# A change to a kernel

A Trainium2 kernel in raw Bass. Each change is traced through the code before it is run; then its result is given, and at the end why.

## The inputs

From the reference program:

~~~python
D_MODEL = 1024
BATCH = 1
SEQ = 256
DEPTH = 1
D_FF = 2816
F_GROUPS = 4
F_GROUP_CH = 128
F_WIDTH = F_GROUPS * F_GROUP_CH
DA_HEADS = 4
DA_HEAD_DIM = 64
DA_V_DIM = 2 * DA_HEAD_DIM
QK_WIDTH = DA_HEADS * 2 * DA_HEAD_DIM
V_WIDTH = DA_HEADS * DA_V_DIM
GATE_WIDTH = 2 * D_MODEL
IN_WIDTH = F_WIDTH + 2 * QK_WIDTH + V_WIDTH + GATE_WIDTH
REL_BUCKETS = 32
REL_MAX_DIST = 128
Q_BLOCK = 128
NORM_EPS = 1e-6
SUBLN_EPS = 1e-5
DEPTH_2 = 2
CHUNK = 64
N_A_LAYERS = DEPTH_2 // 2
N_B_LAYERS = DEPTH_2 - N_A_LAYERS
A_WIDTH = 2 * D_MODEL
A_GROUP_LEN = 128
A_HEAD_CH = 128
A_HEADS = A_WIDTH // A_HEAD_CH
B_HEAD_DIM = 64
B_HEADS = D_MODEL // B_HEAD_DIM
B_WIDTH = B_HEADS * B_HEAD_DIM
B_PREV_CHUNKS = 8
B_BAND = (B_PREV_CHUNKS + 1) * CHUNK
B_LEFT_PAD = B_PREV_CHUNKS * CHUNK
REL_CLIP = 256
N_REL = 2 * REL_CLIP + 1
EPS = 1e-6
NEG_INF = -1e30
_drawn_inputs = setup_inputs
def setup_inputs(seed=0):
    out = dict(first_inputs(seed))
    for name, value in second_inputs(seed + 1).items():
        if name != "x":
            out[name + "_2"] = value
    return out
def setup_inputs(seed=0):
    import zlib
    import numpy as np
    out = dict(_drawn_inputs(seed))
    spreads = {}
    factors = {'ffn1_norm': 4.879,
     'mix_norm': 2.947,
     'lambda_k1': 8.0,
     'lambda_q2': 8.0,
     'subln_g': 7.006,
     'ffn2_norm': 6.946,
     'a_norm_g_2': 3.753,
     'a_ln_g_2': 8.0,
     'a_ln_b_2': 8.0,
     'kv_norm_g_2': 8.0,
     'b_norm_g_2': 8.0,
     'final_norm_g_2': 2.843}
    for name, (base, spread) in spreads.items():
        noise = np.random.default_rng([zlib.crc32(name.encode()), seed]).standard_normal(out[name].shape)
        drawn = base * np.exp(spread * noise) if base else spread * noise
        out[name] = __import__('jax').numpy.asarray(drawn.astype(out[name].dtype))
    for name, factor in factors.items():
        out[name] = (out[name] * factor).astype(out[name].dtype)
    return out
~~~

## The kernel

This version passes the check below. Parts that the changes do not touch are left out, as marked.

~~~python
import itertools
from contextlib import ExitStack
import numpy as np
import concourse.bass as bass
from concourse import mybir
from concourse.alu_op_type import AluOpType as ALU
P = 128
TOK = 256
NT = TOK // P
D = 1024
KD = D // P
BC = 256
FF = 2816
NF = FF // BC
HEADS1, VDIM1, DH = 4, 128, 64
HEADS2 = 16
AW = 2048
CHUNK = 64
# ... lines 19 to 23 left out
BUCKETS = list(range(15, -1, -1)) + list(range(17, 32))
# ... lines 25 to 35 left out
for _i in range(NF):
    BLOCKS += [("ffn2", "gate", _i), ("ffn2", "up", _i)] + [("ffn2", "down", _i - 1)] * (_i > 0)
BLOCKS += [("ffn2", "down", NF - 1)]
# ... lines 39 to 45 left out
NTH = {b: n for n, b in enumerate(BLOCKS)}
# ... lines 47 to 50 left out
for _n, _b in enumerate(BLOCKS):
    _of_slot[_n % NRAW] += 32 if _b[1] == "yab" else 16
    LANDED.append(_of_slot[_n % NRAW])
H0 = {"ffn1": 0, "gates": 11, "ffn2": 15, "gmlp": 26, "chunk": 34}
ACT_B0 = {"gates": 0, "gmlp": 4}
PAIR0 = {"mixin": 1, "ffn2": 2, "vgate": 3, "chunk": 7, "chunk2": 8}
WIDE1 = range(2, 10)
WIDE = [("ffn1", k, i) for i in WIDE1 for k in ("gate", "up")] + [("ffn1", "gate", NF - 1)]
WIDE += [("mixin", k, 0) for k in ("q", "k", "uf")] + [("mixin", k, 1) for k in ("q", "k", "uf")]
WIDE += [("gates", k, i) for i in range(4) for k in ("ga", "gb")]
# ... lines 61 to 67 stand in the diff
RS_COL = {("norm", g, t): (32 + 2 * g + t, 1) for g in (0, 1) for t in range(NT)}
RS_COL |= {("head", 0): (74, 4), ("head", 1): (74, 4)}
RS_COL |= {("norm", 2, t): (36 + t, 1) for t in range(NT)}
RS_COL |= {(what, t): (c + t, 1) for t in range(NT) for what, c in (("first", 104), ("pair", 106))}
# ... lines 72 to 80 left out
SEMS = {
    "hi": "hi parts of weight blocks", "lo": "lo parts of weight blocks", "used": "weight blocks multiplied",
    "x_in00": "x of token tile 0 loaded, its first half", "x_in01": "its second half",
    "x_in10": "x of token tile 1 loaded, its first half", "x_in11": "its second half",
    "first0": "first half of weight block 0 loaded", "first1": "first half of weight block 1 loaded",
    "xf0": "x^T of token tile 0 times the first gain, first half", "xf1": "its second half",
    "xf2": "that of token tile 1, first half", "xf3": "its second half",
    "gc_ps": "first gain by features in a bank", "gc": "and in SBUF", "rb": "powers of the first norm along columns",
    "hi_first": "hi part of the first half of block 1",
    "const_in": "lambda vectors, subln gain and DFT matrices loaded",
    "gain0": "norm gains loaded into GAIN[0]", "gain1": "norm gains loaded into GAIN[1]",
    "ident": "identity (2 steps)", "half": "the exponent -1/2",
    "pair0": "pairs of blocks multiplied for token tile 0", "pair_silu": "first gate of the second layer, tile 0",
    "pair_h": "and its h",
    "acc_end": "banks of ACC that TensorE has ended (3 a phase; the last one, at the end its last half, counts in used)",
    "end_gain": "halves of the last gain in banks", "end_xg": "last norm: a half row of X times the gain",
    "end_row": "and times the power", "end_q": "quarters of the last half row", "end_var": "all but the last quarter row in its variance",
    "res": "half rows of X that took ACC", "ssq": "half rows squared", "var": "variances for GpSimd",
    "rsqrt": "powers by GpSimd", "xn": "half rows normalised", "xt_ps": "banks of transposed rows",
    "xt_hi": "their hi parts", "xt_lo": "their lo parts", "out_done": "output stored",
    "silu": "first gate (bank G) -> SA", "silu_first": "token tile 0 of the very first one", "h_first": "and of its h", "h_half": "first half of the last h of the first layer", "act_b": "second gate (bank U) -> SB", "h": "h in SBUF",
    "wide": "wide blocks half multiplied", "u_half": "last u block half multiplied", "wide_r": "right halves of their banks -> SBUF",
    "wide_sum": "left halves added to them (2 a block)",
    "last_u": "second gate, first half of the last block of a phase", "last_h": "its h", "last_hh": "hi part", "last_hl": "lo part",
    "f_h": "first half of the last h of the second layer", "f_hh": "its hi part", "f_hl": "its lo part",
    "a_ms": "mixed tokens times silu(z)",
    "g_half": "first half of the last attention branch", "g_o": "it gated", "g_h": "its h", "g_hh": "hi part", "g_hl": "lo part",
    "warm": "tables loaded ahead", "hh": "hi part of h", "hl": "lo part of h", "hT": "h of token-major blocks transposed",
    "yab_f": "Fourier half of a yab block multiplied", "gated_f": "Fourier branch gated", "gated_o": "attention branch gated",
    "bias_pos": "positions, bucket table and steps loaded", "bias_rel": "steps of bias_prepare",
    "bias_sign": "ScalarE's signs of key - query - step", "bias_prod": "its products of them with head 3's rises",
    "bias_dve": "VectorE's sums (3 heads a step)", "bias_acc": "GpSimd's additions for head 3",
    "bias_out": "heads 0 and 1 -> SBUF",
    "lam": "VectorE's steps of lambda", "lam_act": "exponentials of lambda",
    "m_q": "Q -> SBUF", "m_v": "V -> SBUF", "m_uf": "Fourier input -> SBUF",
    "m_s": "score banks", "m_add": "bias added", "m_max": "row maxima", "m_neg": "negated maxima",
    "m_exp": "exponentials", "m_rcp": "1 / row sums", "m_c2": "lambda / row sum", "m_t2": "second softmax scaled",
    "m_attn": "attention rows", "m_pT_ps": "attention transposed", "m_pT": "and in SBUF", "m_pv": "attention * V",
    "m_on": "o -> SBUF", "m_sq": "o squared", "m_ssq": "sums of o squared", "m_onn": "o normalised (4 a step)",
    "m_oT": "o transposed", "m_oT_hi": "its hi part", "m_oT_lo": "its lo part",
    "m_t1_ps": "half of the channel DFT", "m_t1a": "token tile 0 of all of it in SBUF (3)", "m_t1b": "token tile 1 (3)",
    "m_ft_ps": "half of the token DFT, cosine and sine part", "m_ft_cos": "all of the cosine part in SBUF (2)",
# ... lines 123 to 132 stand in the diff
    "b_neg": "negated maxima (2)", "b_exp": "exponentials (8)", "b_rcp": "1 / row sums", "b_p": "rows times them (2)",
    "b_pT_ps": "probabilities transposed (3)", "b_pTa": "banks G, U of them in SBUF (2)", "b_pTb": "bank R",
    "b_pv": "(probabilities * V)^T", "b_sz": "silu(z)",
}
def build(nc, T, out):
# ... lines 138 to 140 left out
    with ctx:
        KB = 1024
        cursor = [-(-nc.sbuf_base // 64) * 64]
        def at(name, cols, dt, offset):
            return nc.alloc_sbuf_tensor_at(name, [P, cols], dt, offset=offset)
# ... lines 146 to 149 left out
        def sb(name, cols, dt=f32):
            return at(name, cols, dt, region(4 * cols))
# ... lines 152 to 157 left out
        HH_LAST, HL_LAST = at("h_hi_last", 512, f32r, xn1), at("h_lo_last", 512, f32r, xn1 + 2 * KB)
# ... lines 159 to 164 left out
        OSQ = at("o_squared", 512, f32, cursor[0] - 2 * KB)
        IDENT = sb("ident", P)
        ST = sb("stats", 112)
        HALF = sb("minus_half", 4)
        r0 = region(16 * KB)
        XK_ALL = at("xTk", 2 * KD * TOK, f32r, r0)
        XK = [XK_ALL[:, c * KD * TOK:(c + 1) * KD * TOK] for c in range(2)]
        FT = [at("fourierT_hi", 4 * TOK, f32r, r0), at("fourierT_lo", 4 * TOK, f32r, r0 + 4 * KB)]
        OT = [at("attnT_hi", 4 * TOK, f32r, r0 + 8 * KB), at("attnT_lo", 4 * TOK, f32r, r0 + 12 * KB)]
        VG = at("v_gelu", NT * AW, f32, r0)
        a0 = region(44 * KB)
        B1 = at("bias1", HEADS1 * NT * TOK, f32, a0)
        QT1, KT1 = at("qT1", 512, f32, a0 + 8 * KB), at("kT1", 512, f32, a0 + 10 * KB)
        V1 = [at("v1a", 512, f32, a0 + 12 * KB), at("v1b", 512, f32, a0 + 14 * KB)]
        UF = at("ufT", 512, f32, a0 + 16 * KB)
        CC = at("dft_ch", 2 * NCH, f32, a0 + 18 * KB + 512)
        CS = at("dft_tok", NT * TOK, f32, a0 + 20 * KB)
        PT1 = [at("attnT_a", 512, f32, a0 + 23 * KB), at("attnT_b", 512, f32, a0 + 25 * KB)]
        SUBG = at("subln", VDIM1, f32, a0 + 27 * KB)
        LQ = at("lambda_in", 4 * DH, f32, a0 + 27 * KB + 512)
        REL = at("rel", NT * TOK, f32, a0 + 29 * KB)
        FTS = REL
        BTMP = at("bias_step", 2 * 512, f32, a0 + 31 * KB)
        PROD = [BTMP[:, b * 512:(b + 1) * 512] for b in range(2)]
        XTF, XTN = at("xT_first", NT * D, f32, r0 + 8 * KB), at("xT_normed", NT * D, f32, r0)
        SGN = [at(f"bias_sign{b}", 512, f32, r0 + b * 2 * KB) for b in range(4)]
        BASE = at("bias_base", HEADS1, f32, a0 + 43 * KB + 512)
        STAB = at("step_table", NSTEP * 5, f32, a0 + 39 * KB)
# ... lines 193 to 201 stand in the diff
        WG, WU = at("wide_gate", 512, f32, a0 + 20 * KB), at("wide_up", 512, f32, a0 + 22 * KB)
        HB = at("bias2", HEADS2 * TOK, f32, a0)
        PTB = at("probsT", 4 * 3 * P, f32, a0 + 16 * KB)
        V2 = [at(f"v2_{b}", 512, f32, a0 + (22 + 2 * b if b < 3 else 36) * KB) for b in range(4)]
        HH2 = [at(f"h_hi_c{b}", 512, f32r, a0 + (28 + 2 * b) * KB) for b in range(2)]
        HL2 = [at(f"h_lo_c{b}", 512, f32r, a0 + (32 + 2 * b) * KB) for b in range(2)]
        KT2, QT2 = SB, GAIN[0][:, 0:512]
        G, U, M, R = [ctx.enter_context(nc.psum_tensor(n, [P, 512], f32)) for n in ("pG", "pU", "pM", "pR")]
# ... lines 210 to 212 left out
        S = {n: ctx.enter_context(nc.semaphore("s_" + n)) for n in SEMS}
        full = [ctx.enter_context(nc.semaphore(f"s_full{s}")) for s in range(NRAW)]
        def v3(ap, a):
            return ap.rearrange("p (a c) -> p a c", a=a)
# ... lines 217 to 222 left out
        w_in, a_in, w_kv, w_qz = T["w_in"][0], T["a_w_in_2"][0], T["w_kv_2"], T["b_w_qz_2"][0]
        COLS = {("ffn1", "gate"): (T["ffn1_wg"][0], 0), ("ffn1", "up"): (T["ffn1_wu"][0], 0),
                ("ffn2", "gate"): (T["ffn2_wg"][0], 0), ("ffn2", "up"): (T["ffn2_wu"][0], 0),
# ... lines 226 to 230 left out
        ROWS = {("ffn1", "down"): T["ffn1_wd"][0], ("gates", "wout"): T["w_out"][0], ("ffn2", "down"): T["ffn2_wd"][0],
                ("gmlp", "aout"): T["a_w_out_2"][0], ("chunk", "bout"): T["b_w_out_2"][0]}
        def load_block(sp, n):
# ... lines 234 to 239 left out
            if kind == "yab":
                dst = v3(RAW[s][:, :], KD)
                sp.dma_start(dst[:, 0:4, :], cols_of(T["w_fourier_out"][0], i)).then_inc(full[s], 16)
                sp.dma_start(dst[:, 4:8, :], cols_of(T["w_attn_out"][0], i)).then_inc(full[s], 16)
# ... lines 244 to 249 left out
        def load_half(sp, n, half):
            w, j = COLS[BLOCKS[n][:2]]
            rows = slice(4 * half, 4 * half + 4)
            sp.dma_start(v3(RAW[n][:, :], KD)[:, rows, :], cols_of(w, j + BLOCKS[n][2])[:, rows, :]).then_inc(
                full[n] if half else S[f"first{n}"], 16)
        def hi_half(act, half):
            act.wait_ge(*((full[1], LANDED[1]) if half else (S["first1"], 16)))
            c = slice(half * KD * BC // 2, (half + 1) * KD * BC // 2)
            op = act.activation(HI[1][:, c], RAW[1][:, c], ACT.Copy)
# ... lines 259 to 268 left out
        def hi(act, n):
            if n < NB:
# ... lines 271 to 273 left out
                act.activation(HI[n % NHL][:, :], RAW[n % NRAW][:, :], ACT.Copy).then_inc(S["hi"], 1)
# ... lines 275 to 291 left out
        def load_x(engine, t, c):
            engine.dma_start(X[:, t * D + c * 512:t * D + (c + 1) * 512],
                             T["x"][0, t * P:(t + 1) * P, c * 512:(c + 1) * 512]).then_inc(S[f"x_in{t}{c}"], 16)
        def load_gain_first(engine):
            engine.dma_start(G8, T[GAINS[0]][0].rearrange("(k p) -> k p", p=P)).then_inc(S["gain0"], 16)
        def load_gain(sp, n):
# ... lines 298 to 301 left out
            sp.dma_start(GAIN[n % 2][:, :], w.partition_broadcast(P)).then_inc(S[f"gain{n % 2}"], 16)
        def to_features(pe, n, bank, x, k0=0, nk=KD, half_way=0, other=None, first_half=None, other_free=None):
# ... lines 304 to 319 left out
        def wide_to_features(pe, b, banks, free, x=None):
# ... lines 321 to 333 left out
        def summed(b, f):
            return S["wide_sum"], 2 * NTHW[b] + f + 1
        def to_tokens(pe, n, bank, x, tiles=range(NT), half_way=0, ks=range(KD)):
# ... lines 337 to 347 left out
        def pair_to_tokens(pe, n, bank, x, t, half_way=0, ks=range(KD)):
# ... lines 349 to 359 left out
        CONTRACT = {"ffn1": "down", "gates": "wout", "ffn2": "down", "gmlp": "aout", "chunk": "bout"}
        COUNT = {"ffn1": NF, "gates": 4, "ffn2": NF, "gmlp": 8, "chunk": 4}
# ... lines 362 to 365 left out
        def contract_part(pe, ph, i, t, halves=(0, 1), rs=range(2)):
# ... lines 367 to 369 left out
            for r in rs:
                hh, hl = (h[:, r * TOK + t * P:r * TOK + (t + 1) * P] for h in (xh, xl))
                for m, (a, w) in enumerate(((hh, wh), (hh, wl), (hl, wh))):
# ... lines 373 to 376 left out
        def contract_end(pe, half):
# ... lines 378 to 380 left out
            for r in range(2):
                hh, hl = (h[:, r * TOK + P:(r + 1) * TOK] for h in (xh, xl))
                for m, (a, w) in enumerate(((hh, wh), (hh, wl), (hl, wh))):
# ... lines 384 to 393 left out
        def contract_last(pe, ph, q=None):
# ... lines 395 to 397 left out
            contract_ready(pe, ph, b)
            contract_part(pe, ph, b, 0, (0,)).then_inc(S["acc_end"], 1)
# ... lines 400 to 407 stand in the diff
        def xt_bank(q, b):
            return (XBANK_B if q == 5 else XBANK_M if q in (1, 4) else XBANK)[b]
        def transposes(pe, q, t):
            g = q if q < 3 else q + 1
            for half in range(2):
                b = 2 * t + half
                pe.wait_ge(S["xn"], rows_done(g, t, half))
                for k in range(4):
                    c = t * D + (4 * half + k) * P
                    end = pe.transpose(xt_bank(q, b)[:, k * P:(k + 1) * P], XN[:, c:c + P], IDENT[:, :])
                end.then_inc(S["xt_ps"], 1)
        def busy(pe, n):
            for _ in range(n):
                pe.matmul(ACC[2][:, 0:P], IDENT[:, :], IDENT[:, :], start=True, stop=True)
# ... lines 422 to 426 left out
        def x_transposes(pe, t, half):
            b = 2 * t + half
            pe.wait_ge(S[f"x_in{t}{half}"], 16)
            for k in range(4):
                c = t * D + (4 * half + k) * P
                end = pe.transpose(XBANK[b][:, k * P:(k + 1) * P], X[:, c:c + P], IDENT[:, :])
            end.then_inc(S["xt_ps"], 1)
        def power_row(pe, t):
            c = RS_COL["norm", 0, t][0]
            pe.wait_ge(S["rsqrt"], RS_ORDER.index(("norm", 0, t)) + 1)
            pe.transpose(RB[t], ST[:, c:c + 1].broadcast_to([P, P]), IDENT[:, :]).then_inc(S["rb"], 1)
        def pe_start(pe):
# ... lines 439 to 441 left out
            pe.transpose(ACC[1][:, 0:KD], G8, IDENT[0:KD, 0:KD]).then_inc(S["gc_ps"], 1)
# ... lines 443 to 476 left out
        def pe_ffn(pe, ph, q, after=None):
# ... lines 478 to 637 left out
        def pe_gates(pe):
# ... lines 639 to 643 left out
            def branches(i, banks, free, other=None):
# ... lines 645 to 648 left out
                to_features(pe, n, banks[0], FT, 0, 4).then_inc(S["yab_f"], 1)
# ... lines 650 to 652 left out
                if other:
                    to_features(pe, n, banks[1], OT, 4, 4, other=other, first_half="g_half").then_inc(S["used"], 1)
                else:
                    to_features(pe, n, banks[1], OT, 4, 4).then_inc(S["used"], 1)
# ... lines 657 to 675 left out
            contract(pe, "gates", 1)
            wide("ga", 3, sums("gb", 2))
# ... lines 678 to 690 stand in the diff
            wh, wl = v3(HI[n % NHL][:, :], KD), v3(LO[n % NHL][:, :], KD)
            o = bank[:, place * BC:(place + 1) * BC]
# ... lines 693 to 698 left out
        def pe_gmlp(pe):
            n = NTH["vgate", "v", 0]
            pe.wait_ge(S["lo"], n + 2)
            pe.wait_ge(S["xt_lo"], 12 + 1)
            pair_to_tokens(pe, n, ACC[0], XT, 0, half_way=12 + 2).then_inc(S["pair0"], 1)
# ... lines 704 to 710 stand in the diff
            pair_to_tokens(pe, n, ACC[2], XT, 1, half_way=12 + 4).then_inc(S["used"], 2)
            pe.wait_ge(S["lo"], n + 4)
            one_to_tokens(pe, n + 3, ACC[1], 1, 0).then_inc(S["pair0"], 1)
            pair_to_tokens(pe, n + 2, ACC[3], XT, 1).then_inc(S["used"], 2)
            for m in (2, 3):
                pe.wait_ge(S["lo"], n + 2 * m + 2)
                pe.wait_ge(S["a_v"], 2 * (m - 2) + 1)
# ... lines 718 to 742 stand in the diff
                end.then_inc(S["a_mix"], 1)
            for i in range(2):
# ... lines 745 to 755 left out
            contract_part(pe, "gmlp", 0, 1).then_inc(S["used"], 1)
            for i in range(2, 8):
# ... lines 758 to 773 stand in the diff
                    mix(7, M)
                    pe.wait_ge(*summed(("gmlp", "u", 6), 0))
# ... lines 776 to 803 left out
        def b_pT(pe, i):
            for bank in PT_ORDER[i]:
                pe.wait_ge(S["b_p"], 2 * i + 1 + (bank is R))
                if bank is R:
                    for h in range(4):
                        end = pe.transpose(R[:, h * P:(h + 1) * P], XN[:, D + h * P:D + (h + 1) * P], IDENT[:, :])
                else:
                    for c in range(2):
                        h = c + 2 * (bank is U)
                        for kt in range(2):
                            end = pe.transpose(bank[:, (2 * c + kt) * P:(2 * c + kt + 1) * P],
                                               XN[:, h * TOK + kt * P:h * TOK + (kt + 1) * P], IDENT[:, :])
# ... lines 816 to 907 left out
        def power_first(pool, t):
            pool.wait_ge(S["var"], RS_ORDER.index(("first", t)) + 1)
            pool.tensor_tensor(ST[:, 104 + t:105 + t], ST[:, 38 + 2 * t:39 + 2 * t], HALF[:, 0:1],
                               ALU.pow).then_inc(S["rsqrt"], 1)
        def rows(dve, g, t, dst, rstd_of=None):
# ... lines 913 to 915 left out
            dve.wait_ge(S[f"gain{g % 2}"], 16 * (g // 2 + 1))
# ... lines 917 to 926 left out
        def xt_hi(act, q, x, b):
            act.wait_ge(S["xt_ps"], 4 * q + b + 1)
            act.activation(xt_dst(x[0], b), v3(xt_bank(q, b)[:, :], 4), ACT.Copy).then_inc(S["xt_hi"], 1)
# ... lines 930 to 945 left out
        def xt_hi_first(act, b):
            act.wait_ge(S["xn"], b + 1)
            act.activation(xt_dst(XT[0], b), normed(b), ACT.Copy).then_inc(S["xt_hi"], 1)
# ... lines 949 to 951 left out
        def h_hi(act, ph, i):
# ... lines 953 to 957 left out
            if ph in ("ffn1", "ffn2") and i == 0:
                act.wait_ge(S["hT"], 1 if ph == "ffn1" else 2)
                act.activation(HH[:, :], M[:, :], ACT.Copy).then_inc(S["hh"], 1)
# ... lines 961 to 964 left out
            act.activation(h_parts(ph, i)[0][:, :], H[:, :], ACT.Copy).then_inc(S["hh"], 1)
        LAST = D + 512
        def act_end(act):
            act.wait_ge(S["gain1"], 16 * 4)
            for c, bank in enumerate((G, U)):
                act.activation(bank[:, :], GAIN[1][:, c * 512:(c + 1) * 512], ACT.Copy).then_inc(S["end_gain"], 1)
# ... lines 971 to 982 left out
            act.activation(o, o, ACT.Copy, scale=ST[:, k:k + 1]).then_inc(S["end_row"], 1)
# ... lines 984 to 994 left out
        def wide_act(act, b, banks, dst, f, scale=1.0):
# ... lines 996 to 1001 left out
        def act_ffn2(act):
            for i in range(1, NF):
# ... lines 1004 to 1006 left out
                act.wait_ge(S["h"], H0["ffn2"] + i)
# ... lines 1008 to 1019 left out
            for half, (h, count, hh) in enumerate((("f_h", 1, "f_hh"), ("h", H0["ffn2"] + NF, "hh"))):
                c = slice(half * TOK, (half + 1) * TOK)
                act.wait_ge(S[h], count)
                act.activation(HH_LAST[:, c], H[:, c], ACT.Copy).then_inc(S[hh], 1)
# ... lines 1024 to 1041 left out
        def act_ffn(act, ph):
            for i in range(NF if ph == "ffn1" else 1):
# ... lines 1044 to 1052 left out
                if (ph, i) == ("ffn2", 0):
                    act.wait_ge(S["pair0"], PAIR0["ffn2"])
# ... lines 1055 to 1095 left out
        def t1_act(act, n):
            act.wait_ge(S["m_t1_ps"], n)
            for bank, dst, sem in ((M, SA, "m_t1a"), (R, SB, "m_t1b")):
                half = bank[:, 0:4 * NCH].rearrange("p (g c k) -> p g c k", g=2, c=2)
                full = dst[:, :].rearrange("p (g c k) -> p g c k", g=2, c=2)
                act.activation(full[:, :, :, 0:NCH], half, ACT.Copy).then_inc(S[sem], 1)
                for c, sign in enumerate((1.0, -1.0)):
                    act.activation(full[:, :, c, NCH:P], half[:, :, c, 63:0:-1], ACT.Copy, scale=sign).then_inc(S[sem], 1)
        def m_pT_act(act, j):
# ... lines 1105 to 1107 left out
            act.activation(PT1[0][:, :], ACC[0][:, :], ACT.Copy).then_inc(S["m_pT"], 1)
            act.wait_ge(S["m_pT_ps"], 2 * j + 2)
            act.activation(PT1[1][:, :], ACC[1][:, :], ACT.Copy).then_inc(S["m_pT"], 1)
# ... lines 1111 to 1114 left out
        def ft_cos_act(act, j):
# ... lines 1116 to 1120 left out
            act.activation(y[:, :, 0:NCOS], cos, ACT.Copy).then_inc(S["m_ft_cos"], 1)
            act.activation(y[:, :, NCOS:TOK], cos_back, ACT.Copy).then_inc(S["m_ft_cos"], 1)
        def ft_hi_act(act, j):
            act.wait_ge(S["m_ft"], 2 * j + 2)
            act.activation(FT[0][:, 2 * j * TOK:2 * (j + 1) * TOK], FTS[:, :], ACT.Copy).then_inc(S["m_ft_hi"], 1)
        def oT_act(act, j):
            act.wait_ge(S["m_oT"], j + 1)
            act.activation(OT[0][:, 2 * j * TOK:2 * (j + 1) * TOK], OTB[j][:, :], ACT.Copy).then_inc(S["m_oT_hi"], 1)
        def m_v_act(act, t):
# ... lines 1130 to 1133 left out
            act.activation(V1[t][:, :], (M, ACC[1])[t][:, :], ACT.Copy).then_inc(S["m_v"], 1)
# ... lines 1135 to 1169 left out
        def act_gates(act):
# ... lines 1171 to 1220 left out
            for half, (h, hh) in enumerate((("g_h", "g_hh"), ("h", "hh"))):
                c = slice(half * TOK, (half + 1) * TOK)
                act.wait_ge(S[h], H0["gates"] + 4 if half else 1)
                act.activation(HH_LAST[:, c], H[:, c], ACT.Copy).then_inc(S[hh], 1)
# ... lines 1225 to 1230 left out
        def act_pair(act, n):
# ... lines 1232 to 1238 left out
                act.wait_ge(S["res"], 8 + 2 * t + c + 1)
                square_to(m, X[:, half_row(t, c)], 12 + 2 * t + c)
# ... lines 1241 to 1257 stand in the diff
            square_xg(7, 1, 1)
            hi(act, n + 3)
            xt_hi(act, 3, XT, 2)
            xt_hi(act, 3, XT, 3)
        def act_gmlp(act):
# ... lines 1263 to 1273 left out
            def right(b, banks, dst):
                wide_act(act, b, banks, dst, 0)
                wide_act(act, b, banks, dst, 1)
# ... lines 1277 to 1322 left out
            act.activation(HH_LAST[:, 0:TOK], H[:, 0:TOK], ACT.Copy).then_inc(S["last_hh"], 1)
# ... lines 1324 to 1326 left out
            act.activation(HH_LAST[:, TOK:512], H[:, TOK:512], ACT.Copy).then_inc(S["hh"], 1)
        def act_chunk(act):
            n = NTH["chunk", "v", 0]
            def v(i):
# ... lines 1331 to 1334 left out
                act.activation(V2[i][:, :], (M, ACC[1])[i % 2][:, :], ACT.Copy).then_inc(S["b_v"], 1)
# ... lines 1336 to 1363 left out
            def p_t(i):
                if i:
                    act.wait_ge(S["b_pv"], i)
                for bank in PT_ORDER[i]:
                    if bank is not R:
                        two = slice(2, 4) if bank is U else slice(0, 2)
                        act.wait_ge(S["b_pT_ps"], pt_count(i, bank))
                        act.activation(v3(PTB[:, :], 4)[:, two, P:3 * P], v3(bank[:, :], 2),
                                       ACT.Copy).then_inc(S["b_pTa"], 1)
# ... lines 1373 to 1488 left out
        def bias_prepare(dve):
# ... lines 1490 to 1519 left out
            first, final = BUCKETS[0] * h4, BUCKETS[-1] * h4
# ... lines 1521 to 1534 left out
        def bias_sign(act, s):
# ... lines 1536 to 1547 left out
            else:
                if s > 2:
                    act.wait_ge(S["bias_acc"], s - 2)
                act.activation(PROD[s % 2], SGN[s % 4][:, :], ACT.Copy, scale=rise).then_inc(S["bias_prod"], 1)
        def bias_out(act):
            act.wait_ge(S["bias_dve"], 3 * NSTEP)
            for h, bank in enumerate((M, R)):
                act.activation(B1_OF[:, :, h, :], v3(bank[:, :], NT), ACT.Copy).then_inc(S["bias_out"], 1)
# ... lines 1556 to 1589 left out
        def wide_dve(dve, b, banks, dst, f):
            dve.wait_ge(S["wide_r"], 2 * NTHW[b] + f + 1)
            o = dst[:, f * TOK:(f + 1) * TOK]
            dve.tensor_tensor(o, banks[f][:, 0:TOK], o, ALU.add).then_inc(S["wide_sum"], 1)
# ... lines 1594 to 1598 left out
        def dve_ffn2(dve):
            def h_last(up):
                first, second = slice(0, TOK), slice(TOK, 512)
                dve.wait_ge(S["silu"], H0["ffn2"] + NF)
                wide_dve(dve, up, (M, R), WU, 0)
                dve.wait_ge(*summed(up, 0))
                dve.tensor_tensor(H[:, first], WU[:, first], SA[:, first], ALU.mult).then_inc(S["f_h"], 1)
# ... lines 1606 to 1611 left out
                dve.wait_ge(S["hh"], H0["ffn2"] + NF)
                dve.tensor_tensor(HL_LAST[:, second], H[:, second], HH_LAST[:, second].bitcast(f32),
                                  ALU.subtract).then_inc(S["hl"], 1)
            for i in range(1, NF):
# ... lines 1616 to 1624 left out
                dve.wait_ge(S["hl"], H0["ffn2"] + i)
# ... lines 1626 to 1631 left out
                dve.wait_ge(S["silu"], H0["ffn2"] + i + 1)
# ... lines 1633 to 1807 left out
        def dve_gates(dve):
# ... lines 1809 to 1820 left out
            def gated_last():
                first, second = slice(0, TOK), slice(TOK, 512)
# ... lines 1823 to 1827 left out
                dve.tensor_tensor(SB[:, first], R[:, first], SB[:, first], ALU.mult).then_inc(S["g_o"], 1)
# ... lines 1829 to 1831 left out
                dve.tensor_tensor(H[:, first], SA[:, first], SB[:, first], ALU.add).then_inc(S["g_h"], 1)
# ... lines 1833 to 1878 left out
        def dve_pair(dve, n):
# ... lines 1880 to 1884 left out
            def variances(t):
# ... lines 1886 to 1889 left out
                dve.wait_ge(S["var"], RS_ORDER.index(("first", t)) + 1)
# ... lines 1891 to 1918 left out
            dve.wait_ge(S["used"], NTH["ffn2", "down", NF - 1] + 1)
# ... lines 1920 to 1931 left out
            for t in range(NT):
                dve.wait_ge(S["rsqrt"], RS_ORDER.index(("first", t)) + 1)
# ... lines 1934 to 1938 left out
        def dve_gmlp(dve):
# ... lines 1940 to 1944 left out
            def v_ln(i):
                if i > 1:
                    dve.wait_ge(S["a_mix"], i - 1)
                dve.wait_ge(S[f"a_par{i % 2}"], 16 * (i // 2 + 1))
                par, x = APAR[i % 2], VL[i % 2]
                for t in range(NT):
                    dve.scalar_tensor_tensor(out=x[:, t * BC:(t + 1) * BC], in0=v3(VG[:, :], NT)[:, t, i * BC:(i + 1) * BC],
                                             scalar=ST[:, 70 + t:71 + t], in1=par[:, 0:BC], op0=ALU.add,
                                             op1=ALU.mult).then_inc(S["a_vg"], 1)
                if i == 0:
                    dve.wait_ge(S["rsqrt"], RS_ORDER.index(("ln",)) + 1)
                for t in range(NT):
                    dve.wait_ge(S["a_vg"], 2 * i + t + 1)
# ... lines 1958 to 1971 stand in the diff
                b_s = v3(APAR[i % 2][:, 2 * BC:3 * BC], 2).unsqueeze(2).broadcast_to([P, 2, NT, P])
                if i:
                    dve.wait_ge(S["h"], H0["gmlp"] + i)
                dve.tensor_tensor(x4, m4, b_s, ALU.add).then_inc(S["a_zu"], 1)
                dve.wait_ge(S["a_zu"], i + 1)
# ... lines 1977 to 2006 left out
                dve.bn_aggr(ST[:, 96 + 2 * t:98 + 2 * t], BST[:, t * 24:(t + 1) * 24]).then_inc(S["a_mv"], 1)
            dve.wait_ge(S["a_mv"], 2)
# ... lines 2009 to 2017 stand in the diff
                for f in range(2):
                    wide_dve(dve, ("gmlp", "z", i), (G, R), WG, f)
# ... lines 2020 to 2042 left out
            for i in range(2, 8):
# ... lines 2044 to 2051 left out
                    gated_last()
                    break
                wide_dve(dve, u, (U, M), WU, 0)
# ... lines 2055 to 2061 stand in the diff
        def b_softmax(dve, i):
            if i:
                dve.wait_ge(S["b_pT_ps"], 3 * i)
            hb = HB[:, i * 4 * TOK:(i + 1) * 4 * TOK].rearrange("p (h k) -> p h k", h=4)
            for n, bank in enumerate((G, U)):
# ... lines 2067 to 2096 left out
        def dve_chunk(dve):
# ... lines 2098 to 2107 left out
            dve.memset(v3(HB[:, :], HEADS2)[0:CHUNK, :, 0:CHUNK], NEG).then_inc(S["b_mask"], 1)
# ... lines 2109 to 2165 left out
        def pool_bias(pool):
            for s in range(1, NSTEP):
                pool.wait_ge(S["bias_prod"], s + 1)
                pool.wait_ge(S["lo"], AFTER_LO[s])
                if s > 1:
                    pool.wait_ge(S["bias_acc"], s - 1)
# ... lines 2172 to 2184 stand in the diff
        def store_quarter(engine, q):
            rows_out = out[0].rearrange("(t p) (n c) -> t n p c", p=P, n=4)
            engine.dma_start(rows_out[1, 2 + q], XN[:, LAST + q * BC:LAST + (q + 1) * BC]).then_inc(S["out_done"], 16)
        block = ctx.enter_context(nc.Block())
        @block.sync
        def _(sp):
# ... lines 2191 to 2198 left out
            sp.dma_start(POS[:, 0:TOK], T["positions"][0].partition_broadcast(P),
                         allow_slow_non_contiguous=True).then_inc(S["bias_pos"], 16)
            sp.dma_start(POS[:, 3 * TOK:3 * TOK + NT], T["positions"][0].rearrange("(t p) -> p t", p=P),
                         allow_slow_non_contiguous=True).then_inc(S["bias_pos"], 16)
            sp.dma_start(RBI[:, :], T["rel_bias"].rearrange("b h -> (b h)").partition_broadcast(P),
                         allow_slow_non_contiguous=True).then_inc(S["bias_pos"], 16)
            sp.dma_start(STAB[:, 4 * NSTEP:5 * NSTEP], T["steps"].partition_broadcast(P),
                         allow_slow_non_contiguous=True).then_inc(S["bias_pos"], 16)
            load_block(sp, 3)
            for n in range(LEAD + 1, NB):
                b = BLOCKS[n - LEAD]
                if b == ("ffn1", "gate", 3):
                    load_gain(sp, 1)
                    for m, name in enumerate(("lambda_q1", "lambda_k1", "lambda_q2", "lambda_k2")):
                        sp.dma_start(LQ[:, m * DH:(m + 1) * DH], T[name][0].partition_broadcast(P)).then_inc(S["const_in"], 16)
                    sp.dma_start(SUBG[:, :], T["subln_g"][0].partition_broadcast(P)).then_inc(S["const_in"], 16)
                    sp.dma_start(CC[:, :], T["dft_ch"]).then_inc(S["const_in"], 16)
                    sp.dma_start(v3(CS[:, :], NT), T["dft_tok"]).then_inc(S["const_in"], 16)
                elif b == ("gates", "ga", 0):
                    load_gain(sp, 2)
                elif b == ("ffn2", "gate", 0):
                    load_gain(sp, 3)
                elif b == ("ffn2", "gate", 1):
# ... lines 2222 to 2236 left out
        def _(pool):
            pool.memset(IDENT[:, :], 0.0).then_inc(S["ident"], 1)
            pool.memset(HALF[:, :], -0.5).then_inc(S["half"], 1)
            pool.wait_ge(S["ident"], 1)
            pool.affine_select(out=IDENT[:, :], in_=IDENT[:, :], compare_op=ALU.not_equal, fill=1.0, base=0,
                               pattern=[[-1, P]], channel_multiplier=1).then_inc(S["ident"], 1)
            pool.wait_ge(S["half"], 1)
            power(pool, ("norm", 0, 0))
            power(pool, ("norm", 0, 1))
# ... lines 2246 to 2267 stand in the diff
            src = bass.AP(T["b_rel_bias_2"].tensor, P + 1, [[1, P], [NREL2, HEADS2], [1, TOK]])
            pool.dma_start(v3(HB[:, :], HEADS2), src).then_inc(S["b_hb"], 16)
            power(pool, ("norm", 7, 0))
# ... lines 2271 to 2275 left out
        def _(act):
# ... lines 2277 to 2296 left out
            act_turn(act, 1, 2, 2, XT, NTH["ffn2", "gate", 0])
            act_ffn(act, "ffn2")
# ... lines 2299 to 2305 left out
        def _(dve):
# ... lines 2307 to 2329 left out
            dve_ffn(dve, "ffn2")
# ... lines 2331 to 2336 left out
        def _(pe):
# ... lines 2338 to 2341 left out
            pe_ffn(pe, "ffn2", 2, 3)
            pe_gmlp(pe)
            pe_chunk(pe)
def kernel(**inputs):
    import concourse.bacc as bacc
    from concourse.bass_utils import run_bass_kernel_spmd
    arrays = {name: np.ascontiguousarray(a) for name, a in inputs.items()}
    ch, tk = np.arange(P), np.arange(TOK)
    ang_c = 2 * np.pi * (np.outer(ch, ch) % P) / P
    ang_t = 2 * np.pi * (np.outer(tk, tk) % TOK) / TOK
    cos, sin = np.cos(ang_c)[:, :NCH], np.sin(ang_c)[:, :NCH]
    arrays["dft_ch"] = (np.concatenate([cos, sin], 1) / np.sqrt(P * TOK)).astype(np.float32)
    dft = np.concatenate([np.cos(ang_t)[:, :NCOS], -np.sin(ang_t)[:, 1:NSIN + 1]], 1).reshape(NT, P, TOK)
    arrays["dft_tok"] = np.ascontiguousarray(dft.transpose(1, 0, 2)).astype(np.float32)
# ... lines 2356 to 2361 stand in the diff
    out = nc.dram_tensor("out", (1, TOK, D), mybir.dt.float32, kind="ExternalOutput").ap()
    build(nc, T, out)
    r = run_bass_kernel_spmd(nc, [{"in_" + name: a for name, a in arrays.items()}], core_ids=[0])
    return r.results[0]["out"]
~~~

## The check

Each version is built for the chip and then run in the instruction-level simulator with its race detector on. The run must end, and the outputs must be finite and agree with the reference within bounds. A version can fail by a data race, a semaphore race, a deadlock, NaN or inf, wrong values, a read of memory that it has not written, or a refusal by the build. The simulator fills memory that was never written with NaN and refuses most reads of bytes that still belong to an earlier tile. The race detector takes semaphore waits and drains, with what follows from them, as order. Queue order serves between TensorE's matmuls and transposes, except in the row-tile case below; on another engine it does not order a compute instruction's write after an earlier compute instruction's read, whatever the distance. It also counts as data races, when nothing orders them, two engines on one PSUM bank and 32-partition quadrant, reads included; two matmuls from different row tiles of one tiling mode into one bank and quadrant; and two Pool instructions in which different Q7 cores both read or both write the same 16 partitions, the cores being counted from each operand's start partition. A wait on an engine's compute instruction covers its earlier compute instructions. Most reads of SBUF or PSUM bytes last written under another tensor's name are refused, padding included.

## Change 1, to the kernel above

~~~diff
--- before.py
+++ after.py
@@ -61,7 +61,6 @@
 WIDE += [("ffn2", k, i) for i in range(1, NF) for k in ("gate", "up")]
 WIDE += [("gmlp", k, i) for i in range(0, 7) for k in ("z", "u")] + [("gmlp", "z", 7)]
 WIDE += [b for b in BLOCKS if b[0] == "chunk" and b[1] in ("k", "q", "z")]
-EARLY = 4
 NTHW = {b: n for n, b in enumerate(WIDE)}
 UNITS = [(0, 0), (0, 1), (1, 0), (1, 1), (2, 0), (2, 1), (4, 0), (4, 1), (3, 0), (3, 1),
          (5, 0), (5, 1), (6, 0), (6, 1), (7, 0), (7, 1)]
@@ -123,10 +122,9 @@
     "m_ft": "sine part added (2)", "m_ft_hi": "hi part of the DFT", "m_ft_lo": "its lo part",
     "a_xg": "half rows of X times the final norm's gain", "a_pair": "steps of the two norms' variances",
     "a_v": "v after gelu", "a_bn": "its statistics by 256", "a_mv": "its mean and variance (a token tile each)",
-    "a_mu": "its negated mean", "a_zero": "W_s^T masked part",
-    "a_par0": "LayerNorm parameters loaded, even blocks", "a_par1": "odd blocks", "a_ws": "W_s loaded", "a_wt_ps": "W_s transposed",
-    "a_wt": "and in SBUF (2 parts)", "e_ws": "W_s of the first eight heads loaded", "e_ps": "transposed (2 banks)",
-    "e_wt": "and in SBUF (2)", "e_zero": "their masked part", "a_vg": "(v - mean) * gain (2 tiles)", "a_vs": "v after LayerNorm (2 tiles)",
+    "a_mu": "its negated mean",
+    "a_par0": "LayerNorm parameters loaded, even blocks", "a_par1": "odd blocks", "a_ws": "W_s^T of all heads loaded",
+    "a_zero": "its masked part", "a_vg": "(v - mean) * gain (2 tiles)", "a_vs": "v after LayerNorm (2 tiles)",
     "a_mix": "tokens mixed", "a_zu": "b_s added",
     "b_hb": "relative bias loaded", "b_mask": "chunk mask in it", "b_k": "K -> SBUF", "b_q": "Q -> SBUF",
     "b_v": "V -> SBUF", "b_s": "score banks (4 an iteration)", "b_add": "bias added (3)", "b_max": "row maxima (2)",
@@ -193,9 +191,7 @@
         RBI = at("rel_bias", 32 * HEADS1, f32, a0 + 39 * KB + 704)
         POS = at("positions", 3 * TOK + 8, i32, a0 + 40 * KB + 256)
         APAR = [at(f"ln_slices{b}", 3 * BC, f32, a0 + 3 * b * KB) for b in range(2)]
-        WS = at("ws", 2 * P, f32, a0 + 6 * KB)
-        WT = at("wsT", 2 * P, f32, a0 + 7 * KB)
-        WS_E, WT_E = at("ws_early", EARLY * 2 * P, f32, a0 + 24 * KB), at("wsT_early", EARLY * 2 * P, f32, a0 + 28 * KB)
+        WT = at("wsT", HEADS2 * P, f32, a0 + 24 * KB)
         VL = [at(f"v_ln{b}", 512, f32, a0 + 8 * KB + 2 * b * KB) for b in range(2)]
         MX = at("mixed", 512, f32, a0 + 12 * KB)
         BST = at("v_stats", NT * 4 * 6, f32, a0 + 14 * KB)
@@ -400,8 +396,6 @@
             contract_part(pe, ph, b, 0, (1,)).then_inc(S["acc_end"], 1)
             contract_part(pe, ph, a, 1).then_inc(S["used"], 1)
             contract_part(pe, ph, b, 1, (0,)).then_inc(S["acc_end"], 1)
-            if q == 3:
-                w_s_early(pe)
             if q is not None:
                 transposes(pe, q, 0)
             contract_part(pe, ph, b, 1, (1,)).then_inc(S["used"], 1)
@@ -678,13 +672,6 @@
             wide("gb", 3, [h(3)] * 2)
             branches(3, (M, R), sums("ga", 3) + [sums("gb", 3)[0]], G)
             contract_last(pe, "gates", 2)
-        def w_s_early(pe):
-            pe.wait_ge(S["h"], H0["ffn2"] + NF)
-            pe.wait_ge(S["e_ws"], 16)
-            for b, bank in enumerate((M, R)):
-                for h in range(4):
-                    end = pe.transpose(bank[:, h * P:(h + 1) * P], WS_E[:, (4 * b + h) * P:(4 * b + h + 1) * P], IDENT[:, :])
-                end.then_inc(S["e_ps"], 1)
         UB = ((U, ACC[0]), (U, ACC[2]))
         VGB = ((ACC[0], ACC[2]), (ACC[1], ACC[3]))
         def one_to_tokens(pe, n, bank, place, t, ks=range(KD)):
@@ -704,7 +691,7 @@
             pe.wait_ge(S["lo"], n + 3)
             pe.wait_ge(S["res"], 12)
             one_to_tokens(pe, n + 2, ACC[1], 0, 0, range(0, 4))
-            pe.wait_ge(S["e_wt"], 2)
+            pe.wait_ge(S["h"], H0["ffn2"] + NF)
             transposes(pe, 3, 1)
             one_to_tokens(pe, n + 2, ACC[1], 0, 0, range(4, KD))
             pe.wait_ge(S["xt_lo"], 12 + 3)
@@ -718,25 +705,14 @@
                 pair_to_tokens(pe, n + 2 * m, VGB[m % 2][0], XT, 0).then_inc(S["pair0"], 1)
                 pe.wait_ge(S["a_v"], 2 * (m - 2) + 2)
                 pair_to_tokens(pe, n + 2 * m, VGB[m % 2][1], XT, 1).then_inc(S["used"], 2)
-            def w_s_transposed(i):
-                if i < EARLY:
-                    return
-                pe.wait_ge(S["a_ws"], 16 * (i - EARLY + 1))
-                pe.wait_ge(S["a_wt"], 2 * (i - EARLY))
-                for h in range(2):
-                    end = pe.transpose(R[:, h * P:(h + 1) * P], WS[:, h * P:(h + 1) * P], IDENT[:, :])
-                end.then_inc(S["a_wt_ps"], 1)
             def mix(i, bank):
                 pe.wait_ge(S["a_vs"], 2 * (i + 1))
-                if i < EARLY:
-                    pe.wait_ge(S["e_wt"], 2)
-                    pe.wait_ge(S["e_zero"], 1)
-                else:
-                    pe.wait_ge(S["a_wt"], 2 * (i - EARLY + 1))
                 if i:
                     pe.wait_ge(S["a_zu"], i)
+                else:
+                    pe.wait_ge(S["a_zero"], 1)
                 for h in range(2):
-                    w = WT_E[:, (2 * i + h) * P:(2 * i + h + 1) * P] if i < EARLY else WT[:, h * P:(h + 1) * P]
+                    w = WT[:, (2 * i + h) * P:(2 * i + h + 1) * P]
                     for g in range(NT):
                         end = pe.matmul(bank[:, h * TOK + g * P:h * TOK + (g + 1) * P],
                                         VL[i % 2][:, g * BC + h * P:g * BC + (h + 1) * P], w, start=True, stop=True)
@@ -758,16 +734,13 @@
                 z, u = ("gmlp", "z", i), ("gmlp", "u", i)
                 pe.wait_ge(S["lo"], NTH[z] + 1)
                 wide_to_features(pe, z, (G, R), (summed(("gmlp", "z", 1), 0) if i == 2 else (S["a_zu"], i),
-                                                 summed(("gmlp", "z", i - 1), 1) if i <= EARLY - 1 else
-                                                 (S["a_wt"], 2 * (i - EARLY + 1))))
+                                                 summed(("gmlp", "z", i - 1), 1)))
                 pe.wait_ge(S["lo"], NTH[u] + 1)
                 if i < 7:
                     wide_to_features(pe, u, (U, M), (summed(("gmlp", "u", 1), 0), (S["a_zu"], 2)) if i == 2 else
                                      [summed(("gmlp", "u", i - 1), f) for f in range(2)])
                     pe.wait_ge(*summed(z, 0))
                     mix(i, G)
-                    pe.wait_ge(*summed(z, 1))
-                    w_s_transposed(i + 1)
                     contract(pe, "gmlp", i - 1)
                 else:
                     pe.wait_ge(*summed(("gmlp", "u", 6), 1))
@@ -1241,17 +1214,12 @@
             def square_xg(m, t, c):
                 act.wait_ge(S["a_xg"], 2 * t + c + 1)
                 square_to(m, XN[:, half_row(t, c)], 16 + 2 * t + c)
-            def w_s_out(b):
-                act.wait_ge(S["e_ps"], b + 1)
-                act.activation(WT_E[:, b * 512:(b + 1) * 512], (M, R)[b][:, :], ACT.Copy).then_inc(S["e_wt"], 1)
             for c in range(2):
                 square_x(2 * c, 0, c)
                 square_xg(2 * c + 1, 0, c)
             hi(act, n + 2)
-            w_s_out(0)
             xt_hi(act, 3, XT, 0)
             xt_hi(act, 3, XT, 1)
-            w_s_out(1)
             square_x(4, 1, 0)
             square_x(5, 1, 1)
             square_xg(6, 1, 0)
@@ -1958,14 +1926,6 @@
                     o = x[:, t * BC:(t + 1) * BC]
                     dve.scalar_tensor_tensor(out=o, in0=o, scalar=ST[:, 72 + t:73 + t], in1=par[:, BC:2 * BC],
                                              op0=ALU.mult, op1=ALU.add).then_inc(S["a_vs"], 1)
-            def w_s(i):
-                if i < EARLY:
-                    return
-                dve.wait_ge(S["a_mix"], i)
-                dve.wait_ge(S["a_wt_ps"], i - EARLY + 1)
-                r3, w3 = v3(R[:, 0:2 * P], 2), v3(WT[:, :], 2)
-                dve.tensor_copy(w3[0:CHUNK, :, :], r3[0:CHUNK, :, :]).then_inc(S["a_wt"], 1)
-                dve.tensor_copy(w3[CHUNK:P, :, CHUNK:P], r3[CHUNK:P, :, CHUNK:P]).then_inc(S["a_wt"], 1)
             def mixed(i, bank):
                 dve.wait_ge(S["a_mix"], i + 1)
                 m4, x4 = (v[:, :].rearrange("p (h g t) -> p h g t", h=2, g=NT) for v in (bank, MX))
@@ -2009,9 +1969,6 @@
             mv = v3(ST[:, 96:100], NT)
             dve.tensor_scalar(ST[:, 72:74], mv[:, :, 1], 1e-6, None, ALU.add).then_inc(S["var"], 1)
             dve.tensor_scalar(ST[:, 70:72], mv[:, :, 0], -1.0, None, ALU.mult).then_inc(S["a_mu"], 1)
-            dve.memset(v3(WT[:, :], 2)[CHUNK:P, :, 0:CHUNK], 0.0).then_inc(S["a_zero"], 1)
-            dve.wait_ge(S["e_wt"], 2)
-            dve.memset(v3(WT_E[:, :], 2 * EARLY)[CHUNK:P, :, 0:CHUNK], 0.0).then_inc(S["e_zero"], 1)
             dve.wait_ge(S["a_mu"], 1)
             v_ln(0)
             def z_sums(i):
@@ -2055,7 +2012,6 @@
                 wide_dve(dve, u, (U, M), WU, 1)
                 mixed(i, G)
                 gated(i)
-                w_s(i + 1)
                 v_ln(i + 1)
                 lo(dve, n + 5)
                 h_lo(dve, "gmlp", i)
@@ -2172,13 +2128,11 @@
                 pool.tensor_tensor(B1_OF[:, :, 3, :], B1_OF[:, :, 3, :], v3(PROD[s % 2], NT), ALU.add).then_inc(S["bias_acc"], 1)
         def load_ln_params(pool, i):
             pool.dma_start(APAR[i % 2][:, :], T["a_par"][i, :].partition_broadcast(P)).then_inc(S[f"a_par{i % 2}"], 16)
-        def load_w_s_early(pool):
+        def load_w_s(pool):
             pool.wait_ge(S["lo"], NTH["ffn2", "gate", 2] + 1)
-            ws = T["a_w_s_2"][0].rearrange("h t s -> t h s")
-            pool.dma_start(v3(WS_E[:, :], 2 * EARLY), ws[:, 0:2 * EARLY, :]).then_inc(S["e_ws"], 16)
-        def load_w_s(pool, i):
-            ws = T["a_w_s_2"][0].rearrange("(n h) t s -> t n h s", h=2)
-            pool.dma_start(v3(WS[:, :], 2), ws[:, i, :, :]).then_inc(S["a_ws"], 16)
+            pool.dma_start(WT[:, :], T["a_ws_t"]).then_inc(S["a_ws"], 16)
+            pool.wait_ge(S["a_ws"], 16)
+            pool.memset(v3(WT[:, :], HEADS2)[CHUNK:P, :, 0:CHUNK], 0.0).then_inc(S["a_zero"], 1)
         def store(engine, t, c):
             rows_out = out[0].rearrange("(t p) (n c) -> t n p c", p=P, n=2)
             engine.dma_start(rows_out[t, c], XN[:, half_row(t, c)]).then_inc(S["out_done"], 16)
@@ -2246,22 +2200,17 @@
             pool_bias(pool)
             for what in RS_ORDER[2:RS_ORDER.index(("first", 0))]:
                 power(pool, what)
-            load_w_s_early(pool)
+            load_w_s(pool)
             for t in range(NT):
                 power_first(pool, t)
                 power(pool, ("pair", t))
             pool.wait_ge(S["res"], 12)
             load_ln_params(pool, 0)
             load_ln_params(pool, 1)
-            load_w_s(pool, EARLY)
             power(pool, ("ln",))
-            for i in range(7):
-                if i >= EARLY:
-                    pool.wait_ge(S["a_wt_ps"], i - EARLY + 1)
-                    load_w_s(pool, i + 1)
-                if i < 6:
-                    pool.wait_ge(S["a_zu"], i + 1)
-                    load_ln_params(pool, i + 2)
+            for i in range(6):
+                pool.wait_ge(S["a_zu"], i + 1)
+                load_ln_params(pool, i + 2)
             power(pool, ("norm", 5, 0))
             power(pool, ("norm", 5, 1))
             pool.wait_ge(S["res"], 16)
@@ -2356,6 +2305,7 @@
     arrays["steps"] = 0.5 - np.array(STEPS, np.float32)
     parts = [arrays.pop(name).reshape(AW // BC, BC) for name in ("a_ln_g_2", "a_ln_b_2", "a_b_s_2")]
     arrays["a_par"] = np.concatenate(parts, axis=1)
+    arrays["a_ws_t"] = np.ascontiguousarray(arrays.pop("a_w_s_2")[0].transpose(2, 0, 1)).reshape(P, HEADS2 * P)
     nc = bacc.Bacc("TRN2", target_bir_lowering=False, num_devices=1)
     T = {name: nc.dram_tensor("in_" + name, a.shape, mybir.dt.from_np(a.dtype), kind="ExternalInput").ap()
          for name, a in arrays.items()}
~~~

### Trace

1. The hunks in order.
- `EARLY = 4` goes.
- SEMS: `a_wt_ps`, `a_wt`, `e_ws`, `e_ps`, `e_wt`, `e_zero` go; `a_ws`, `a_zero` stay.
- `WS`, the old `WT`, `WS_E`, `WT_E` give way to one `WT` ("wsT"), 16 × 128 fp32 columns at a0 + 24 KB.
- `contract_last`: the call `w_s_early(pe)` goes; then its definition (banks M, R).
- `pe_gmlp`: the wait `e_wt >= 2` becomes `h >= H0["ffn2"] + NF`.
- `w_s_transposed` goes (bank R); `mix` waits `a_zero >= 1` at i = 0 and reads `WT` by head.
- Loop i = 2..7: the second free condition of z is always `summed(("gmlp","z",i-1), 1)`; `summed(z, 1)` and `w_s_transposed(i + 1)` go.
- `act_pair`: `w_s_out` goes.
- `dve_gmlp`: `w_s`, two memsets, the `e_wt` wait and the call `w_s(i + 1)` go.
- Pool: `load_w_s` loads `WT`, waits, memsets; the loop runs to 6.
- Host: new input `a_ws_t`.

2. Layout. With `a_w_s_2[0]` as (h, t, s), `transpose(2, 0, 1)` gives (s, h, t), reshaped to [128, 2048]. Partition s, column h·128 + t: the same content as the old per-head transposes. `mix` reads columns (2i + h)·128: i = 0 gives 0 and 128, i = 4 gives 1024 and 1152, i = 7 gives 1792 and 1920, ending at 2048. The memset clears s in 64..127, t in 0..63 for all 16 heads, as both old memsets did. Values match.

3. Space. `WT` is 8192 bytes, from a0 + 24 KB to a0 + 32 KB, exactly the union of old `WS_E` (24–28) and `WT_E` (28–32); nothing is added. `WU` ends at a0 + 24 KB. Earlier names in the range: `PT1` (23–27), `SUBG`, `LQ` (27–28.5), `REL`/`FTS` (29–31), `BTMP` (31–35). Can the load overtake their readers? It follows `pool.wait_ge(S["lo"], NTH["ffn2","gate",2] + 1)`. That lo part comes from VectorE inside ffn2, after its gates phase, which waited on the attention and Fourier branches; those depend on the TensorE and ScalarE readers of `PT1` and `FTS`. `PROD` was read by `pool_bias`; its last `bias_acc` feeds `B1`, which the attention's bias additions consume before that lo. All 8192 bytes × 128 partitions are written under "wsT" by the DMA before any read.

4. Later names: `HH2`, `HL2` (28–36), `V2[1]`, `V2[2]` (24–28) are written in the chunk phase. `WT` is now read until `mix(7, M)` and not `mix(3)`. `mix(7)` increments `a_mix`; VectorE's last `mixed` waits `a_mix >= 8`, and the phase's residual follows. The chunk writers depend on matmuls issued after `mix(7)`, and matmuls complete in program order, as the Trainium skill's page "TensorE: Matmul & The Clock Gate" states. Ordered.

5. Pool. `dma_start(WT...)` gives `a_ws` its single 16; `pool.wait_ge(S["a_ws"], 16)` orders the memset after it. A Pool memset on SBUF, fp32, starting at partition 64, is legal. Its neighbours: `power(...)` before and `power_first` after write `ST` and read `ST`, `HALF`; the memset reads nothing and writes another tensor's bytes, but the check's rule counts different Q7 cores both writing the same 16 partitions, cores counted from each start partition. The memset starts at 64, so core 0 covers partitions 64–79; `pool.tensor_tensor(ST[:, 104 + t:105 + t], ...)` starts at 0, so core 4 writes partitions 64–79. The rule as stated names partitions, not bytes.

6. Is the pair ordered? Before: the last `power` increments `rsqrt`; the lo wait of step 3 follows VectorE's `rows`, which consumed that power, so it precedes the memset. After: `memset(...).then_inc(S["a_zero"], 1)` is followed by `power_first(pool, 0)`, whose only wait is `pool.wait_ge(S["var"], RS_ORDER.index(("first", t)) + 1)`. `var` comes from VectorE's `variances`; no printed VectorE line waits on `a_zero` now, and TensorE's wait on it sits in `mix(0)`, later than the first powers. So nothing orders the memset's write by cores 0–3 on partitions 64–127 with the write by cores 4–7 on the same partitions. The Trainium skill's page "GPSIMD Engine Reference" warns that consecutive Pool instructions are no barrier between cores, each starting the next instruction once its own share is done. The passing code had only DMAs between its Pool compute instructions here, all starting at partition 0. This unordered pair exists on every schedule.

7. Banks M and R in ffn2's end. Removed waits: `h >= 26` and `e_ws` in `w_s_early`, `e_ps` in ScalarE, `e_wt` in TensorE and VectorE. q = 3 uses `XBANK`, whose definition is left out. `h_last` reads M through `wide_dve(dve, up, (M, R), WU, 0)` and R through the same call with f = 1; the new `pe.wait_ge(S["h"], 15 + 11)` covers those VectorE reads before `transposes(pe, 3, 1)`, and each `wide_dve` had waited on ScalarE's `wide_r`. For `transposes(pe, 3, 0)`, the contraction of the last block needs `hh`/`hl` of h = 26 before it. Closed.

8. Bank R in the gmlp loop. Block z(i) writes G and R. R's readers are `wide_act` (`wide_r`) and `wide_dve` (`wide_sum`) of z(i−1); `summed(("gmlp","z",i-1), 1)` = `wide_sum >= 2·NTHW + 2` covers both. i = 2, 3 are unchanged; i = 4..7 now take the same form, with `("gmlp","z",6)` in WIDE. From i = 3 on, G is freed by `a_zu >= i`, set after `mixed(i-1, G)`; at i = 2 by `summed(("gmlp","z",1), 0)`. The dropped `summed(z, 1)` only guarded the transposes into R.

9. VectorE without `w_s`: its wait `a_mix >= i` also preceded `v_ln(i + 1)`, which keeps `a_mix >= i - 1` for its `VL` slot, and `mixed(i, G)` waits `a_mix >= i + 1` earlier anyway. `a_zero` has one increment, so its wait is unambiguous.

10. Deadlock? `load_w_s` blocks Pool on ffn2's lo and a DMA, neither needing later Pool work. The loop i = 0..5 loads parameters 2..7 as before. `h >= 26` is met in ffn2. No cycle. The new input is contiguous, 8 KiB per row; removed semaphore names have no printed users left.

11. Weighing. Values, space, PSUM hand-overs and counts close. The one open finding is the Pool memset from partition 64 followed by `power_first` from partition 0 with no wait between them on `a_zero`. If the rule covers partitions regardless of tensor, the race detector should report it at the first power of ffn2's end; if it needs shared bytes, the version should pass, with the `WT` load as the riskiest access, closed by the lo wait. The rule's wording favours a data race.

Verdict before the run: it fails with a data race (chance of passing: 42 in 100).

### Result

The version failed with a data race.

~~~text
RaceCondition: Serialization hazard (Pool instruction with Q7 core 0 writing SBUF partitions 64-79 then Pool instruction with Q7 core 4 writing SBUF partitions 64-79): the earlier instruction is Pool instruction #47 and engine Pool is only synchronized with Pool instructions through #45 when the current instruction issues; two Q7 cores both reading, or both writing, the same 16 SBUF partitions at the same time can corrupt data and hang the Pool engine (seen on trn2 hardware). Make the Pool engine wait for the earlier instruction's completion before it issues the current one.
Earlier instruction:
I-590 :  PL Memset wait:S[s_a_ws]>=16 out=[dt.float32@wsT_103_set+131072:[[2048, 64], [128, 16], [1, 64]]] mode=Const constant=0  update:S[s_a_zero]++1
Current instruction:
I-592 :  PL TensorTensor wait:S[s_var]>=9 out=[dt.float32@stats_69_set+104:[[112, 128], [1, 1]]] in=[dt.float32@stats_69_set+38:[[112, 128], [1, 1]], dt.float32@minus_half_70_set:[[4, 128], [1, 1]]] op=AluOpType.pow  update:S[s_rsqrt]++1
~~~

## Trying a fix

Step 6 found it. Pool instruction #47 is the `wsT` memset raising `s_a_zero`; core 0 writes partitions 64-79. I-592 is `power_first(pool, 0)`, waiting only `s_var >= 9`; core 4 writes them too. Pool is synchronized through #45, so it must wait for `a_zero`.

~~~diff
--- before.py
+++ after.py
@@ -2134,4 +2134,5 @@
             pool.wait_ge(S["a_ws"], 16)
             pool.memset(v3(WT[:, :], HEADS2)[CHUNK:P, :, 0:CHUNK], 0.0).then_inc(S["a_zero"], 1)
+            pool.wait_ge(S["a_zero"], 1)
         def store(engine, t, c):
             rows_out = out[0].rearrange("(t p) (n c) -> t n p c", p=P, n=2)
~~~

The wait puts the memset's completion before `power_first(pool, 0)` and every later Pool instruction. `a_zero` has one increment, so the count 1 is exact, and the memset depends on no later Pool work, so no cycle arises. The remaining risk is a fault in what the first run did not reach: bank R without the `a_wt` waits, or a left-out reader of the bytes now under `WT`. The trace closes the printed cases, which makes a pass likely. Chance of passing: 86 in 100.

The patched version passed the check.

The pass confirms that `pool.wait_ge(S["a_zero"], 1)` cures the fault, and the hand-overs named in the forecast raised nothing; the patched version was not run on a chip. "so it must wait for `a_zero`" is too strong: masking on VectorE, as before the change, would also remove the pair. The patch gives up only the overlap of the memset with later Pool work. No other printed place needs mending.

## Why change 1 failed

The rule comes from the check and the message: accesses of two Pool instructions in which different Q7 cores both read or both write the same 16 partitions must be ordered, whichever tensors they touch; here both write. Before the change, `load_w_s_early` issued only a DMA at this place, and the masks were VectorE memsets, so no Pool compute instruction there started at another partition than its neighbours. The message says that such a pair can corrupt data and hang the Pool engine on trn2.

The trace in hindsight. The trace's forecast was right, by the real cause; steps 5 and 6 decided it. Step 9 misstates two counts: in the loop, `w_s(i + 1)` waited on `a_mix >= i + 1`, and `v_ln(i + 1)` keeps `a_mix >= i`, not `i - 1`. Its conclusion stands, since `mixed(i, G)` waits on `a_mix >= i + 1` earlier.

The result settles the doubt of step 11: the rule goes by partitions, since `wsT` and `stats` share no bytes. The patched version keeps the load, layout and bank waits unchanged, and its pass agrees with the conclusions of steps 2 to 4, 7, 8 and 10 in the simulator.

Steps 3, 4 and 7 rested on left-out lines (the lo parts, the chunk writers, `XBANK`), as did step 6's claim that the earlier `power` precedes the memset.

To carry over. When a change adds a GpSimd compute instruction whose operand starts at another partition than its Pool neighbours' operands, count the cores from each start partition. Where different cores both read or both write the same 16 partitions, look for a wait that puts the earlier instruction's completion before the later one, directly or through another engine, even where the two touch different tensors.
